# A change to a kernel

A Trainium2 kernel in raw Bass. Each change is traced through the code before it is run; then its result is given, and at the end why.

## The inputs

From the reference program:

~~~python
D_MODEL = 1024
BATCH = 1
SEQ = 512
DEPTH = 1
DEC_BATCH = 8
DEC_SEQ = 1
PAST_LEN = 2048
PAGE_SIZE = 128
HEAD_DIM = D_MODEL // 16
NSA_HEADS = 8
NSA_KV_HEADS = 2
NSA_GROUP = NSA_HEADS // NSA_KV_HEADS
MLSTM_HEADS = 4
POOL_GROUPS = 4
NSA_W = NSA_HEADS * HEAD_DIM
KV_W = NSA_KV_HEADS * HEAD_DIM
MLSTM_W = MLSTM_HEADS * HEAD_DIM
POOL_W = POOL_GROUPS * HEAD_DIM
MIX_W = NSA_W + MLSTM_W + POOL_W
IN_SPLITS = (NSA_W, 6 * KV_W, 3 * NSA_HEADS, 3 * MLSTM_W, 2 * MLSTM_HEADS, MLSTM_W, POOL_W)
IN_W = NSA_W + 6 * KV_W + 3 * NSA_HEADS + 3 * MLSTM_W + 2 * MLSTM_HEADS + MLSTM_W + POOL_W
CMP_STRIDE = 16
CMP_LEN = 2 * CMP_STRIDE
SLC_BLOCK = 64
SLC_RATIO = SLC_BLOCK // CMP_STRIDE
N_SEL = 16
WINDOW = 512
Q_BLOCK = 128
MLSTM_CHUNK = 64
POOL_WINDOWS = (2, 4, 8, 16)
POOL_STATE = 15
D_FF = 2816
FFN_CONV = 3
RMS_EPS = 1e-6
NEG = -1e30
FORCE = 1e6
kernel_name = 'hybrid_nsa_mlstm_pool_decoder_step'
~~~

The reference program's inputs, by name, type and shape:

~~~text
x_prompt: float32 [1, 512, 1024]
x_sample: float32 [8, 1, 1024]
cache_k: float32 [1, 160, 128, 2, 2, 64]
cache_v: float32 [1, 160, 128, 2, 2, 64]
cache_win_k: float32 [1, 8, 512, 2, 64]
cache_win_v: float32 [1, 8, 512, 2, 64]
state_mlstm_C: float32 [1, 8, 4, 64, 64]
state_mlstm_n: float32 [1, 8, 4, 64]
state_mlstm_m: float32 [1, 8, 4]
state_pool: float32 [1, 8, 15, 256]
state_ffn_conv: float32 [1, 8, 2, 5632]
page_table: int32 [8, 16]
c_prompt: float32 [1, 1024]
c_sample: float32 [8, 1024]
norm1_g: float32 [1, 1024]
norm2_g: float32 [1, 1024]
ada_w: float32 [1, 1024, 6144]
ada_b: float32 [1, 6144]
w_in: float32 [1, 1024, 2592]
nsa_cmp_pos: float32 [1, 2, 32, 64]
nsa_cmp_w: float32 [1, 2, 64, 64]
nsa_cmp_b: float32 [1, 2, 64]
mlstm_gate_b: float32 [1, 8]
pool_w: float32 [1, 4, 64, 64]
pool_scale: float32 [1, 256]
w_out: float32 [1, 1024, 1024]
ffn_w_up: float32 [1, 1024, 5632]
ffn_conv_w: float32 [1, 3, 5632]
ffn_conv_b: float32 [1, 5632]
ffn_w_down: float32 [1, 2816, 1024]
final_g: float32 [1024]
~~~

## The kernel

This version passes the check below. Parts that the changes do not touch are left out, as marked.

~~~python
from contextlib import ExitStack
import numpy as np
import concourse.bass as bass
from concourse import mybir
F32 = mybir.dt.float32
F32R = mybir.dt.float32r
I32 = mybir.dt.int32
ALU = mybir.AluOpType
ACT = mybir.ActivationFunctionType
AX = mybir.AxisListType.X
P = 128
D = 1024
KD = D // P
S = 512
NB = 8
T = S + NB
# ... lines 17 to 32 left out
EPS = 1e-6
(T_Q, T_KC, T_VC, T_KS, T_KW, T_MK, T_MQ, T_MO, T_PU, T_G, T_VS, T_VW, T_MV) = (0, 4, 5, 6, 7, 8, 10, 12, 14, 16, 17, 18, 19)
N_IN = 21
# ... lines 36 to 42 stand in the diff
def _layout(parts):
    at, out = 0, {}
    for name, n in parts:
# ... lines 46 to 48 left out
PAR, NPAR = _layout([("g1", 8), ("g2", 8), ("gf", 8), ("ada_b", 48), ("conv_w", 132), ("conv_b", 44), ("pool_s", 2),
                     ("wpos", 64), ("bk", 1), ("gate_b", 1), ("igb", 1), ("fgb", 1), ("c", 72),
                     ("cw", 256), ("bv", 128), ("pw", 256), ("mn", 64), ("mm", 1)])
CON, NCON = _layout([("ident", 128), ("ones", 128), ("mean", 128), ("cq", 128), ("ct", 128), ("cadd", 124), ("cmul", 124),
# ... lines 53 to 59 stand in the diff
        for j in range(half * FH, (half + 1) * FH):
            part2 += [("up", j, KD), ("up", FC + j, KD)]
        part2 += [(f"down{half}", m, FH) for m in range(KD)]
    return part1, part2
PART1, PART2 = plan()
N_A = 16 + N_IN
LATE = [("ada", t, KD) for t in range(40, 48)]
ITEMS = PART1 + PART2 + LATE
CHUNK0 = [sum(i[2] for i in ITEMS[:n]) for n in range(len(ITEMS) + 1)]
NSLOT = CHUNK0[-1] // KD
NMAIN = NSLOT - len(LATE)
SPLIT = [g for g in range(NMAIN) if g >= len(PART1) or PART1[g][0] == "in"]
PART2_AT = {(kind, t): m for m, (kind, t, _) in enumerate(PART2)}
def residuals(m):
    return sum(kind != "up" for kind, _, _ in PART2[:m + 1])
def last_up(j):
    return j % FH == FH - 1
def places():
    out = []
    for g in range(NSLOT):
        turn = (g - N_A) % (RAW + EXTRA)
# ... lines 81 to 87 stand in the diff
            out.append(("raw", (N_A + turn) % RAW))
        else:
            out.append(("raw", g % RAW))
    return out
TOKEN_ITEMS = [n for n, (kind, t, _) in enumerate(PART1) if kind == "in" and t >= N_FM]
PLACE = places()
BEFORE = [max((o for o in range(g) if PLACE[o] == PLACE[g]), default=None) for g in range(NSLOT)]
def events(first, last):
    soft = {9: "slc_exp", 18: "flip"}
    out, pend = [], []
    for n in range(first, last):
        kind, t, _ = PART1[n]
        out.append(("lin", n))
        out += pend
        pend = [("turn", n)] if kind == "ada" else []
        if n - N_A in soft:
            out.append(("soft", soft[n - N_A]))
        if (kind, t) == ("in", 3):
            pend.append(("q",))
        if kind == "in" and 4 <= t < 4 + 2 * NB:
            b = (t - 4) // 2
            out.append(("slc", b, t % 2))
            if t % 2:
                pend.append(("cmp", b))
                if b:
                    out.append(("blocks", b - 1))
            if (b, t % 2) == (NB - 1, 1):
# ... lines 115 to 125 stand in the diff
        def sb(name, shape, dt=F32):
            return ctx.enter_context(nc.sbuf_tensor(name, shape, dt))
        def sem(name):
            return ctx.enter_context(nc.semaphore(name))
        base = -(-nc.sbuf_base // 32) * 32
        arena = sb("arena", [P, 30210])
        def at(name, col, shape, dt=F32):
            return nc.alloc_sbuf_tensor_at(name, shape, dt, offset=base + 4 * col)
        mix = arena[:, 0:4160].rearrange("p (k n) -> p k n", k=KD)
        hR = at("hR", 4160, [P, 2, KD, T], F32R)
        fR = at("fR", 12480, [P, 2, FH, T], F32R)
# ... lines 137 to 143 stand in the diff
                  (big[:, 17 * T:17 * T + 2 * NPG * P], big[:, T_MK * T:T_MK * T + 2 * NPG * P])]
        x = sb("x", [P, KD, T])
        raw = sb("raw", [P, RAW, KD, P])
        wR = sb("wR", [P, 2, 2, KD, P], F32R)
# ... lines 148 to 152 left out
        mod = sb("mod", [P, 48, 9])
        sc = sb("sc", [P, KD, 32])
        sc2 = sb("sc2", [P, KD, 9])
        ab = sb("ab", [P, KD, 9])
        sq = sb("sq", [P, 2, T])
        rstd = sb("rstd", [P, T])
# ... lines 159 to 165 left out
        def lay(at, parts):
            out = []
            for n in parts:
# ... lines 169 to 180 stand in the diff
        tmpv = cst
        KEEP = 4160
        ctmp, kN, wj, dt_, wk, hN, r36, mro, hot = lay(KEEP, [1024, 1024, 1280, 1024, 256, 1024, 512, 512, HOT])
        mrow = arena[:, KEEP + 7168:KEEP + 8192].rearrange("p (a n) -> p a n", a=2)
        kN = kN.rearrange("p (t i n) -> p t i n", t=2, i=ST)
        dt_ = dt_.rearrange("p (a n) -> p a n", a=2)
        wj = (wj, arena[:, 0:1280])
        wk = [v.rearrange("p (j n) -> p j n", j=ST) for v in (wk, arena[:, 1280:1536])]
# ... lines 189 to 234 left out
        fold = sb("fold", [P, 32])
        place = arena[:, 28712:28896]
        strips = [slice(32 * j, 32 * j + 32) for j in range(4)]
# ... lines 238 to 240 left out
        ps = ctx.enter_context(nc.psum_tensor("ps", [P, 8, 512], F32))
        def con_(name, a=0, b=None, rows=P):
            at, n = CON[name]
            return con[0:rows, at + a:at + (n if b is None else b)]
        def par_(name, a=0, b=None, lo=0, hi=P):
            at, n = PAR[name]
            return par[lo:hi, at + a:at + (n if b is None else b)]
        ident = con_("ident")
        hr = [slice(0, HD), slice(HD, P)]
        x_landed, par_landed, con_landed = sem("x_landed"), sem("par_landed"), sem("con_landed")
        raw_landed = [sem(f"raw_landed{i}") for i in range(RAW)]
        early_landed = [sem(f"early_landed{i}") for i in range(EARLY_GROUP[-1] + 1)]
        extra_landed = [sem(f"extra_landed{i}") for i in range(EXTRA)]
        hi_ready, lo_ready = sem("hi_ready"), sem("lo_ready")
        slot_done = sem("slot_done")
        item_done = sem("item_done")
        tokens_done, tokens_evac = sem("tokens_done"), sem("tokens_evac")
        turn_done, turn_evac = sem("turn_done"), sem("turn_evac")
        h_hi, h_lo, hs_hi = sem("h_hi"), sem("h_lo"), sem("hs_hi")
        hot_landed, ltri_landed = sem("hot_landed"), sem("ltri_landed")
        f_ready, f_hi, f_lo = sem("f_ready"), sem("f_hi"), sem("f_lo")
# ... lines 262 to 267 left out
        rec_landed = sem("rec_landed")
        ffst_landed = sem("ffst_landed")
        memset_done = sem("memset_done")
# ... lines 271 to 277 stand in the diff
        qs_ready = sem("qs_ready")
        slc_scored, slc_evac = sem("slc_scored"), sem("slc_evac")
        comp_done, pooled_ready = sem("comp_done"), sem("pooled_ready")
        blocks_done, blocks_evac = sem("blocks_done"), sem("blocks_evac")
        cmp_scored, cmp_evac, sst_moved = sem("cmp_scored"), sem("cmp_evac"), [sem(f"sst_moved{i}") for i in range(2)]
        cwT_done, cwT_evac, wq_done, qw_ready, scm_ready = (sem("cwT_done"), sem("cwT_evac"), sem("wq_done"), sem("qw_ready"),
# ... lines 284 to 312 left out
        def item_ready(eng, n):
            c = CHUNK0[n + 1]
            if c % KD == 0:
                eng.wait_ge(slot_done, c // KD)
            else:
# ... lines 318 to 337 stand in the diff
        block = ctx.enter_context(nc.Block())
        @block.sync
        def _(sp):
            def load_slot(g):
                old = BEFORE[g]
                if old in SPLIT:
                    sp.wait_ge(lo_ready, SPLIT.index(old) + 1)
                elif old is not None:
                    sp.wait_ge(slot_done, old + 1)
                sp.dma_start(raw_slot(g), wst[g, :, :].rearrange("p (k n) -> p k n", k=KD)).then_inc(landed(g), 16)
# ... lines 348 to 351 left out
            def load_half(i):
# ... lines 353 to 356 left out
                for j, pg in enumerate(page_numbers(i)):
                    sp.dma_start(pages[:, s, j, :], cacheA[bass.ds(pg, 1), :, :].rearrange("a p n -> (a p) n"))\
                      .then_inc(cache_landed[s], 16)
            for k in range(KD):
                sp.dma_start(x[:, k, :], xT[:, k, :]).then_inc(x_landed, 16)
                if k == 1:
                    sp.dma_start(par[:, :], par_d).then_inc(par_landed, 16)
# ... lines 364 to 371 stand in the diff
            sp.wait_ge(comp_done, 2 * NB)
            sp.wait_ge(slc_scored, 2 * NB)
            for b in range(0, NB, 4):
                sp.dma_start(kwin[:, b:b + 4, :], winK[:, b:b + 4, :]).then_inc(win_landed, 16)
            sp.wait_ge(evac_act, N_A)
# ... lines 377 to 441 left out
            sp.wait_ge(h_hi, 2 * KD)
            sp.wait_ge(h_lo, 2 * KD)
# ... lines 444 to 446 left out
            with sp.Fori(0, rounds) as q:
                for s in range(RAW):
                    sp.wait_ge(lo_ready, q * RAW + (SPLIT.index(g0 + s - RAW) + 1))
                    sp.dma_start(raw[:, (g0 + s) % RAW, :, :],
                                 wst[bass.ds(q * RAW + (g0 + s), 1), :, :].rearrange("a p (k n) -> (a p) k n", k=KD))\
                      .then_inc(raw_landed[(g0 + s) % RAW], 16)
            for g in range(g0 + rounds * RAW, NMAIN):
                load_slot(g)
            sp.wait_ge(f_lo, FC)
# ... lines 456 to 464 left out
        def _(pool):
# ... lines 466 to 469 left out
            def value_products(h):
                b, s = h // 2, h % 2
                pool.wait_ge(cache_landed[s], 16 * HALF * (b + 1))
                if h:
                    pool.wait_ge(vmul_used, h)
                nc.gpsimd.tensor_tensor(tmpv.rearrange("p (a n j) -> p a n j", a=HALF, j=16),
                                        pages[:, s, :, 2 * P:3 * P].rearrange("p a (n j) -> p a n j", j=16),
                                        par_("wpos", 32, 48).unsqueeze(1).unsqueeze(1).broadcast_to([P, HALF, 8, 16]),
                                        ALU.mult).then_inc(vmul_ready, 1)
            chain = [0]
            def link(ins):
                chain[0] += 1
                ins.then_inc(pool_step, 1)
                pool.wait_ge(pool_step, chain[0])
            def pool_heads():
                for t in range(2):
# ... lines 486 to 500 left out
                    link(G.tensor_scalar(md[:, t, 16:S], md[:, t, 16:S], con_("rw", t, t + 1), None, ALU.mult))
                    link(G.tensor_tensor(md[:, t, 16:S], md[:, t, 16:S], pT[:, T_PU + t, 16:S], ALU.subtract))
# ... lines 503 to 507 left out
                            link(G.tensor_tensor(zsum[hr[g], t, :], zsum[hr[g], t, :], zs[hr[g], t, :, c], ALU.add))
                    link(G.tensor_scalar(zsum[:, t, :], zsum[:, t, :], con_("rw", t, t + 1), None, ALU.mult))
# ... lines 510 to 517 stand in the diff
                    pool.wait_ge(rec_landed, 32)
                    pool.wait_ge(mmix_ready, 1)
                    pool_heads()
                if i == N_IN + 2:
                    for v, (hq, b, r) in enumerate(UNITS):
# ... lines 523 to 529 stand in the diff
                nc.gpsimd.tensor_tensor(wR[:, i % 2, 1, :, :], raw[:, g % RAW, :, :], wR[:, i % 2, 0, :, :].bitcast(F32),
                                        ALU.subtract).then_inc(lo_ready, 1)
# ... lines 532 to 581 stand in the diff
                    n = ev[1]
                    if n >= 2:
# ... lines 584 to 591 stand in the diff
                    product(n)
                elif ev[0] == "turn":
                    n = ev[1]
                    pe.wait_ge(evac_act, n + 1)
                    if count["turn"] >= 2:
                        pe.wait_ge(turn_evac, count["turn"] - 1)
                    mm(ps[:, 2 * (n % 2) + 1, 0:9], turned(n, count["turn"]), fold[:, 0:9], start=True, stop=True).then_inc(turn_done, 1)
                    count["turn"] += 1
                elif ev[0] == "tokens":
                    n = ev[1]
                    pe.wait_ge(evac_act, n + 1)
# ... lines 603 to 606 left out
                elif ev[0] == "slc":
                    _, b, s = ev
                    pe.wait_ge(cache_landed[s], 16 * HALF * (b + 1))
                    pe.wait_ge(qs_ready, 1)
                    if count["slc"]:
                        pe.wait_ge(slc_evac, count["slc"])
# ... lines 613 to 624 left out
                elif ev == ("q",):
                    pe.wait_ge(qs_ready, 1)
                    pe.wait_ge(cwT_evac, 1)
                    mm(ps[:, 4, 256:256 + 64], kct[:, 0:P], qs[:, :, :], start=True, stop=True)
                    mm(ps[0:64, 4, 320:321], qs[:, :, :], par_("bk"), start=True, stop=True).then_inc(wq_done, 1)
# ... lines 630 to 640 left out
                elif ev[0] == "blocks":
# ... lines 642 to 646 left out
                    mm(ps[0:NCB, 5, 0:P], con_("ones", 0, NCB, 1), par_("bv", hi=1), start=False, stop=True)\
                        .then_inc(blocks_done, 1)
                elif ev[0] == "cmp":
                    b = ev[1]
                    pe.wait_ge(cmp_evac, b + 1)
                    mm(ps[0:64, 7, 0:NCB], place[:, 56 - 8 * b:120 - 8 * b], scs[:, b % 2, 0:NCB], start=(b == 0), stop=False)
                    mm(ps[0:64, 7, 0:NCB], place[:, 120 - 8 * b:184 - 8 * b], scs[:, b % 2, 1:NCB + 1], start=False, stop=(b == NB - 1))\
                        .then_inc(cmp_scored, 1)
            for ev in EVENTS_A:
# ... lines 656 to 662 stand in the diff
            for t in range(2):
                for i in range(ST):
                    last = nc.tensor.transpose(ps[:, 4 + t, i * P:(i + 1) * P], pT[:, T_MK + t, i * P:(i + 1) * P], ident)
            last.then_inc(kn_T, 1)
            for c, t in enumerate([T_MQ, T_MQ + 1, T_MK, T_MK + 1, T_G]):
# ... lines 668 to 675 left out
            mm(ps[0:NCP, 6, P:2 * P], con_("ones", 0, NCP, 1), par_("bv", hi=1), start=False, stop=True).then_inc(blocks_done, 1)
# ... lines 677 to 704 left out
            mm(ps[0:64, 6, 384 + NB:384 + 2 * NB], qs[:, :, :], sT[:, T_KW, :], start=True, stop=True).then_inc(snew_done, 1)
            def row_broadcast(hh):
# ... lines 707 to 710 left out
                mm(ps[:, 7, :], hot[0:4, hh * P:(hh + 1) * P], mro[0:4, :], start=True, stop=True).then_inc(bc_done, 1)
# ... lines 712 to 727 left out
            for q in range(21):
# ... lines 729 to 737 left out
                if q == 14:
                    pe.wait_ge(imp_in, 1)
                    pe.wait_ge(bc_evac, 4)
                    mm(ps[0:64, 7, 0:NCB], con_("grp", rows=64), scm[:, 0:NCB], start=True, stop=True).then_inc(imp_done, 1)
# ... lines 742 to 746 left out
                    last = nc.tensor.transpose(ps[:, 4 + t, i * P:(i + 1) * P], hN[:, i, t * P:(t + 1) * P], ident)
            last.then_inc(hT_done, 1)
            pe.wait_ge(wsc_evac, 2)
# ... lines 750 to 756 stand in the diff
                mm(ps[:, 4 + t, :], par_("pw", t * P, (t + 1) * P), md[:, t, :], start=True, stop=True)
                last = mm(ps[:, 6, t * NB:(t + 1) * NB], par_("pw", t * P, (t + 1) * P), mds[:, t, :], start=True, stop=True)
            last.then_inc(pool_mm, 1)
# ... lines 760 to 830 left out
            for m, (kind, t, _) in enumerate(PART2):
                if m >= 2:
                    old, ot, _ = PART2[m - 2]
# ... lines 834 to 838 left out
                if kind == "out" and t == KD - 1:
                    norm_total(1)
                    for i in range(len(LATE)):
                        raw_wait(pe, NMAIN + i)
# ... lines 843 to 851 left out
            norm_total(2)
        @block.scalar
        def _(act):
            A = nc.scalar.activation
            chain = [0]
            def link(ins):
                chain[0] += 1
                ins.then_inc(act_step, 1)
                act.wait_ge(act_step, chain[0])
# ... lines 861 to 877 stand in the diff
                g = SPLIT[i]
                raw_wait(act, g)
                if i >= 2:
# ... lines 881 to 887 stand in the diff
                    A(hR[:, 0, k, 0:S], sq[:, k % 2, 0:S], ACT.Identity, bias=mod[:, shift + k, 0:1]).then_inc(h_hi, 1)
            nc.scalar.preload_act_table_set("natural_log_exp_and_others")
            act.wait_ge(par_landed, 16)
            A(sc2[:, :, :], par_("c").rearrange("p (k n) -> p k n", k=KD), ACT.Exp, scale=-1.0).then_inc(silu_exp, 1)
            act.wait_ge(cwT_done, 1)
            A(kct[:, 0:P], ps[:, 6, 0:P], ACT.Identity).then_inc(cwT_evac, 1)
# ... lines 894 to 900 stand in the diff
                    act.wait_ge(turn_done, count["turn"] + 1)
# ... lines 902 to 916 stand in the diff
                        if n >= N_A and n in BEFORE:
                            load_weights(BEFORE.index(n))
                        if count["ada"] >= 2:
                            act.wait_ge(turn_done, count["ada"] - 1)
                        A(turned(n, count["ada"]), ps[:, 2 * (n % 2), 0:P], ACT.Identity).then_inc(evac_act, 1)
                        count["ada"] += 1
                        return
                    scale = SCALE if T_MK <= t < T_MK + 2 else 1.0
                    two = ps[:, 2 * (n % 2):2 * (n % 2) + 2, 0:TH]
                    if t < N_FM:
                        A(sT[:, t, :], two[:, 1, TH - NB:TH], ACT.Identity, scale=scale)
                        A(pT[:, t, :].rearrange("p (a n) -> p a n", a=2), two, ACT.Identity, scale=SCALE if t < T_KC else scale)\
                            .then_inc(evac_act, 1)
                    else:
                        if TOKEN_ITEMS.index(n) >= 2:
                            act.wait_ge(tokens_done, TOKEN_ITEMS.index(n) - 1)
                        A(sq[:, n % 2, :].rearrange("p (a n) -> p a n", a=2), two, ACT.Identity).then_inc(evac_act, 1)
                    if t == 3:
                        act.wait_ge(evac_act, n + 1)
# ... lines 936 to 940 left out
                elif ev[0] == "tokens":
                    n = ev[1]
                    t = PART1[n][1]
                    act.wait_ge(tokens_done, TOKEN_ITEMS.index(n) + 1)
# ... lines 945 to 947 left out
                    if t < T_MV:
                        A(vn[:, :, (t - T_VS) * P:(t - T_VS + 1) * P], one.rearrange("p (i n) -> p i n", i=ST),
                          ACT.Identity).then_inc(tokens_evac, 1)
                    else:
# ... lines 952 to 954 left out
                        A(vm[:, :, 2 * (t - T_MV):2 * (t - T_MV) + 2, 0:HD], v, ACT.Identity).then_inc(tokens_evac, 1)
                elif ev[0] == "slc":
                    _, b, s = ev
                    count["slc"] += 1
                    act.wait_ge(slc_scored, count["slc"])
# ... lines 960 to 962 left out
                    A(sst[:, at:at + 256], ps[:, 6, s * 256:s * 256 + 256], ACT.Identity).then_inc(slc_evac, 1)
                    if s:
                        if b >= 2:
                            act.wait_ge(cmp_scored, b - 1)
                        A(scs[:, b % 2, :], ps[:, 4, b % 2 * P:b % 2 * P + P], ACT.Identity).then_inc(cmp_evac, 1)
                        act.wait_ge(slc_evac, 2 * b + 2)
                        for j in range(4):
                            r = 32 * j + b % 4 * 8
                            act.dma_start(sall[8 * b:8 * b + 8, 0:2048].rearrange("p (s j n) -> p s j n", s=2, j=4)[:, :, j, :],
                                          sst[r:r + 8, b % 2 * S:b % 2 * S + S].rearrange("p (s n) -> p s n", s=2)).then_inc(sst_moved[b % 2], 16)
                elif ev[0] == "blocks":
                    act.wait_ge(blocks_done, ev[1] + 1)
                    A(vc[0:NCB, ev[1], :], ps[0:NCB, 5, 0:P], ACT.Identity).then_inc(blocks_evac, 1)
                elif ev == ("cmp", NB - 1):
                    act.wait_ge(cmp_scored, NB)
                    A(scm[:, 0:NCB], ps[0:64, 7, 0:NCB], ACT.Identity, bias=ssx[:, 14:15]).then_inc(scm_ready, 1)
# ... lines 979 to 985 stand in the diff
                act.wait_ge(moved, 64 * NB // 2)
            act.wait_ge(pooled_ready, NB + 1)
            for t in range(2):
                last = A(kN[:, t, :, :], ps[:, 4 + t, :].rearrange("p (i n) -> p i n", i=ST), ACT.Identity)
            last.then_inc(kn_evac, 1)
            act.wait_ge(sn_T, 1)
            A(sn[0:NB, 0:512], ps[0:NB, 0, :], ACT.Identity)
            last = A(sn[0:NB, 6 * P:7 * P], ps[0:NB, 1, 0:P], ACT.Identity)
# ... lines 994 to 999 left out
            A(vcp[0:NCP, :], ps[0:NCP, 6, P:2 * P], ACT.Identity).then_inc(blocks_evac, 1)
            act.wait_ge(az_ready, 1)
            link(A(lfo[0:4, :], lfo[0:4, :], ACT.Exp, scale=-1.0))
            A(lfo[0:4, :], lfo[0:4, :], ACT.Ln, bias=1.0).then_inc(ln_ready, 1)
            for q in range(2):
                act.wait_ge(wsc_done, q + 1)
                A(sst[:, q * S:(q + 1) * S], ps[:, 2, :], ACT.Identity).then_inc(wsc_evac, 1)
                act.wait_ge(wsc_evac, q + 1)
                for j in range(4):
                    b = 4 * q + j
                    act.dma_start(swin[8 * b:8 * b + 8, 0:S], sst[40 * j:40 * j + 8, q * S:(q + 1) * S]).then_inc(w_moved, 16)
# ... lines 1011 to 1015 left out
            for q in range(16):
# ... lines 1017 to 1019 left out
                for head in ([0] if q == 0 else [hh + 1] if j == 2 and hh < 3 else []):
                    act.wait_ge(bc_done, head + 1)
                    A(mrow[:, head % 2, :], ps[:, 7, :], ACT.Identity).then_inc(bc_evac, 1)
# ... lines 1023 to 1028 left out
                if q == 11:
# ... lines 1030 to 1032 left out
                    A(scm[:, 0:NCB], scm[:, 0:NCB], ACT.Exp, bias=ssx[:, 1:2], scale=SCALE, accum_out=ssx[:, 2:3]).then_inc(sx_out, 1)
                if q == 13:
                    act.wait_ge(sx_in, 2)
                    A(swin[0:64, 0:T], swin[0:64, 0:T], ACT.Exp, bias=ssx[:, 4:5], scale=SCALE, accum_out=ssx[:, 5:6]).then_inc(sx_out, 1)
                if q == 14:
                    act.wait_ge(saz_ready, 1)
                    link(A(mv[:, 4:5], mv[:, 4:5], ACT.Exp, scale=-1.0))
                    A(mv[:, 4:5], mv[:, 4:5], ACT.Ln, bias=1.0).then_inc(sln_ready, 1)
# ... lines 1041 to 1055 left out
            for k in range(NU + 3):
                if k >= 3:
# ... lines 1058 to 1062 left out
                    A(prT[:, v % 2, :, 0:n], ps[:, 4:6, 0:n], ACT.Identity).then_inc(pt_act, 1)
                if k < NU:
# ... lines 1065 to 1068 left out
                    for g in range(2):
                        last = A(pr[k % 3][:, g, 0:n], ps[:, 2 * (k % 2) + g, 0:n], ACT.Exp,
                                 bias=nmx[:, k % 2, g:g + 1], accum_out=sm[:, k % 2, g:g + 1])
                    last.then_inc(p_exp, 1)
            N2 = len(PART1)
            for k in range(KD):
                if k == 0:
                    act.wait_ge(mix_ready, 1)
                A(hR[:, 0, k, :], mix[:, k, :], ACT.Identity).then_inc(h_hi, 1)
            nhi = N_IN + 2
            def f_high(j):
                act.wait_ge(f_ready, j + 1)
                if j == FH:
                    act.wait_ge(evac_dve, residuals(PART2_AT["down0", KD - 1]))
                A(fR[:, 0, j % FH, :], yab[:, 1, :], ACT.Identity).then_inc(f_hi, 1)
            for m, (kind, t, _) in enumerate(PART2):
# ... lines 1085 to 1094 left out
                if kind == "out":
                    act.wait_ge(x_ready, t + 1)
                    squares(1, t)
                    if t == KD - 1:
# ... lines 1099 to 1102 left out
                        A(lateT.rearrange("p (a n) -> p a n", a=2), ps[:, 6:8, :], ACT.Identity).then_inc(late_evac, 1)
                elif kind == "up":
# ... lines 1105 to 1112 left out
                    if b == 1 and j:
                        act.wait_ge(f_lo, j)
                    if v == 0:
                        act.wait_ge(zero_done, 1)
                    A(zb[:, b, 2:T + 2].rearrange("p (a n) -> p a n", a=2), ps[:, 2 * (n % 2):2 * (n % 2) + 2, 0:TH],
                      ACT.Identity).then_inc(y_ready, 1)
                    act.wait_ge(y_ready, 2 * v + 1)
                    A(yab[:, b, :], zb[:, b, 2:T + 2], ACT.Identity, bias=par_("conv_b", t, t + 1),
                      scale=par_("conv_w", 3 * t + 2, 3 * t + 3)).then_inc(y_ready, 1)
# ... lines 1122 to 1140 left out
        def _(dve):
            V = nc.vector
            chain = [0]
            def link(ins):
                chain[0] += 1
                ins.then_inc(dve_step, 1)
                dve.wait_ge(dve_step, chain[0])
            def root(n):
                dve.wait_ge(root_ready, n + 1)
# ... lines 1150 to 1156 stand in the diff
                link(V.tensor_tensor(sc2[:, :, 0:NB], x[:, :, S:T], rstd[:, S:T].unsqueeze(1).broadcast_to([P, KD, NB]), ALU.mult))
                link(V.tensor_tensor(sc2[:, :, 0:NB], sc2[:, :, 0:NB], ab[:, :, 1:9], ALU.mult))
                V.tensor_tensor(sc2[:, :, 0:NB], sc2[:, :, 0:NB], mod[:, shift:shift + KD, 1:9], ALU.add).then_inc(h_sample, 1)
                for k in range(KD + 1):
                    if k < KD:
# ... lines 1162 to 1168 stand in the diff
                        V.scalar_tensor_tensor(hR[:, 1, k - 1, 0:S], sq[:, (k - 1) % 2, 0:S], mod[:, shift + k - 1, 0:1],
                                               hR[:, 0, k - 1, 0:S].bitcast(F32), ALU.add, ALU.subtract)\
                            .then_inc(h_lo, 1)
                        dve.wait_ge(h_lo, n * 2 * KD + k)
            def half_sums(h):
                b, s = h // 2, h % 2
                dve.wait_ge(vmul_ready, h + 1)
                V.tensor_reduce(poolA.rearrange("p k n -> p (k n)")[:, 64 * s:64 * s + 64], tmpv.rearrange("p (n j) -> p n j", j=16),
# ... lines 1177 to 1201 left out
            link(V.memset(sc[:, :, :], 0.0))
            link(V.memset(place[:, :], 0.0))
            dve.wait_ge(silu_exp, 1)
            link(V.tensor_scalar(sc2[:, :, :], sc2[:, :, :], 1.0, None, ALU.add))
            link(V.reciprocal(sc2[:, :, :], sc2[:, :, :]))
            dve.wait_ge(con_landed, 16)
            link(V.tensor_reduce(fold[:, :], ident.rearrange("p (j c) -> p c j", j=4), AX, ALU.add))
# ... lines 1209 to 1219 stand in the diff
                    half_sums(h)
                if b >= 2:
                    dve.wait_ge(blocks_done, b - 1)
                V.tensor_tensor(pooled[:, b % 2, 0:NCB], poolA.rearrange("p k n -> p (k n)")[:, 0:NCB],
                                poolB.rearrange("p k n -> p (k n)")[:, 1:NCB + 1], ALU.add).then_inc(pooled_ready, 1)
                dve.wait_ge(pooled_ready, b + 1)
            dve.wait_ge(evac_act, N_A)
# ... lines 1227 to 1230 left out
            V.tensor_tensor(pooled[:, :, 0:NCP], poolA[:, :, 0:NCP], poolB[:, :, 1:NCP + 1], ALU.add).then_inc(pooled_ready, 1)
# ... lines 1232 to 1293 left out
                link(V.tensor_tensor(mv[:, 2:3], mv[:, 1:2], par_("mm"), ALU.add))
# ... lines 1295 to 1427 left out
            for k in range(NU + 5):
                if k < NU:
                    hq, i, r = UNITS[k]
                    two = ps[:, 2 * (k % 2):2 * (k % 2) + 2, :]
# ... lines 1432 to 1434 left out
                    V.tensor_reduce(nmx[:, k % 2, :], two[:, :, 0:(i + 1) * P], AX, ALU.max, negate=True).then_inc(mx_ready, 1)
# ... lines 1436 to 1474 left out
            for k in range(KD):
                dve.wait_ge(h_hi, KD + k + 1)
                V.tensor_tensor(hR[:, 1, k, :], mix[:, k, :], hR[:, 0, k, :].bitcast(F32), ALU.subtract).then_inc(h_lo, 1)
            def residual(m, gate, done):
                kind, t, _ = PART2[m]
# ... lines 1480 to 1493 left out
            def f_low(j):
                dve.wait_ge(f_hi, j + 1)
                V.tensor_tensor(fR[:, 1, j % FH, :], yab[:, 1, :], fR[:, 0, j % FH, :].bitcast(F32), ALU.subtract).then_inc(f_lo, 1)
# ... lines 1497 to 1569 left out
def _stream(w):
    ada, w_in, w_out, up, down = (np.asarray(w[n])[0] for n in ("ada_w", "w_in", "w_out", "ffn_w_up", "ffn_w_down"))
# ... lines 1572 to 1578 left out
    src = {"ada": _chunks(ada), "in": _chunks(cols), "out": _chunks(rows), "up": _chunks(up), "down": _chunks(down)}
# ... lines 1580 to 1617 left out
    put("mm", np.tile(np.asarray(w["state_mlstm_m"])[0].T.reshape(32, 1), (4, 1)))
    return p
def kernel(**w):
# ... lines 1621 to 1664 left out
    new = lambda a, b: np.stack([a, b], axis=1)
# ... lines 1666 to 1681 left out
~~~

## The check

Each version is built for the chip and then run in the instruction-level simulator with its race detector on. The run must end, and the outputs must be finite and agree with the reference within bounds. A version can fail by a data race, a semaphore race, a deadlock, NaN or inf, wrong values, a read of memory that it has not written, or a refusal by the build. The simulator fills memory that was never written with NaN and refuses most reads of bytes that still belong to an earlier tile.

## Change 1, to the kernel above

~~~diff
--- before.py
+++ after.py
@@ -36,7 +36,7 @@
 N_FM = 17
 TH = T // 2
 EARLY = 16
-EARLY_GROUP = [0, 1, 2, 2, 3, 3, 3, 3, 4, 4, 4, 4, 5, 5, 5, 5]
+EARLY_GROUP = [i // 4 for i in range(EARLY)]
 EXTRA = 3
 RAW = 3
 FH = FC // 2
@@ -53,7 +53,7 @@
                      ("rw", 2), ("rcnt", 32), ("grp", 64), ("newm", 8)])
 HOT = 4 * P
 def plan():
-    part1 = [("ada", t, KD) for t in range(16)] + [("in", t, KD) for t in range(N_IN)]
+    part1 = [("ada", t + s, KD) for c in range(4) for t in (8 + 2 * c, 2 * c) for s in range(2)] + [("in", t, KD) for t in range(N_IN)]
     part1 += [("ada", t, KD) for t in range(16, 40)]
     part2 = [("out", m, KD) for m in range(KD)]
     for half in range(2):
@@ -81,7 +81,7 @@
         if g < EARLY:
             out.append(("early", g))
         elif g >= NMAIN:
-            out.append(("early", g - NMAIN))
+            out.append(("late", g - NMAIN))
         elif N_A <= g < len(PART1) and turn >= RAW:
             out.append(("extra", turn - RAW))
         elif N_A <= g < len(PART1):
@@ -115,11 +115,8 @@
                 pend.append(("blocks", b))
         if kind == "in" and t >= N_FM:
             pend.append(("tokens", n))
-        if n == 15:
-            out += pend
-            pend = []
     return out + pend
-EVENTS_A, EVENTS_B = events(0, N_A), events(N_A, len(PART1))
+EVENTS_A, EVENTS_B = events(18, N_A), events(N_A, len(PART1))
 def trunk_kernel(nc, xT, wst, par_d, con_d, hot_d, ltri_d, pt_d, cacheA, cacheV, winK, winV, mC, mst, plst, ffst,
                  o_y, o_fm, o_vn, o_st, o_snv, o_wk, o_wv, o_C, o_m, o_pool, o_sC, o_sn, o_sm, o_spool, o_ffp, o_ffs):
     with ExitStack() as ctx:
@@ -137,7 +134,8 @@
         big = arena[:, 12480:27464]
         pT = big[:, 0:17 * T].rearrange("p (t n) -> p t n", t=17)
         pages = big[:, 17 * T:17 * T + 2 * HALF * 384].rearrange("p (s j n) -> p s j n", s=2, j=HALF)
-        early = [v[:, g * D:(g + 1) * D] for v in (big, arena[:, 4160:12480]) for g in range(EARLY // 2)]
+        early = [arena[:, 0:D], arena[:, D:2 * D]] + [big[:, g * D:(g + 1) * D] for g in (12, 13, 8, 9, 10, 11, 4, 5, 6, 7, 0, 1, 2, 3)]
+        late = [big[:, g * D:(g + 1) * D] for g in range(len(LATE))]
         extra = [arena[:, 4160 + at:4160 + at + D] for at in (1024, 2048, 6144)]
         kwin = big[:, 17 * T:17 * T + NB * S].rearrange("p (b n) -> p b n", b=NB)
         vpages = [v.rearrange("p (s j n) -> p s j n", s=2, j=NPG) for v in
@@ -169,12 +167,12 @@
                 out.append(arena[:, at:at + n])
                 at += n
             return out
-        qw, poolA, poolB, scs, modn, sst = lay(0, [17 * P - 112, P, P, 2 * P, 256, 1024])
+        qw, poolA, poolB, scs, _, sst = lay(0, [17 * P - 112, P, P, 2 * P, 256, 1024])
         tmp = qw[:, 0:S]
         scs = scs.rearrange("p (a n) -> p a n", a=2)
         poolA = poolA.rearrange("p (k n) -> p k n", k=2)
         poolB = poolB.rearrange("p (k n) -> p k n", k=2)
-        modn = modn.rearrange("p (a n) -> p a n", a=2)
+        modw = sst.rearrange("p (a n) -> p a n", a=2)
         sn, gN, cout, smr, cst = lay(27464, [1152, 96, 260, 214, 1024])
         gN = gN.rearrange("p (i n) -> p i n", i=ST)
         cout = cout.rearrange("p (h n) -> p h n", h=4)
@@ -271,7 +269,8 @@
         early_out, state_out, end_out = sem("early_out"), sem("state_out"), sem("end_out")
         late_done, late_evac, late_turned = sem("late_done"), sem("late_evac"), sem("late_turned")
         sum_ready, total_done = sem("sum_ready"), sem("total_done")
-        sq_ready, sq_used, root_ready = sem("sq_ready"), sem("sq_used"), sem("root_ready")
+        sq_ready, root_ready = sem("sq_ready"), sem("root_ready")
+        group_turned, mod_ready = sem("group_turned"), sem("mod_ready")
         eps_ready, silu_exp, silu_ready = sem("eps_ready"), sem("silu_exp"), sem("silu_ready")
         xn_ready, h_sample = sem("xn_ready"), sem("h_sample")
         evac_act, evac_dve = sem("evac_act"), sem("evac_dve")
@@ -318,20 +317,22 @@
                 eng.wait_ge(item_done, sum(CHUNK0[i + 1] % KD != 0 for i in range(n + 1)))
         def raw_slot(g):
             kind, i = PLACE[g]
-            return raw[:, i] if kind == "raw" else (early if kind == "early" else extra)[i].rearrange("p (k n) -> p k n", k=KD)
+            return raw[:, i] if kind == "raw" else {"early": early, "extra": extra, "late": late}[kind][i].rearrange("p (k n) -> p k n", k=KD)
         def landed(g):
             kind, i = PLACE[g]
-            if kind == "early":
+            if kind in ("early", "late"):
                 return early_landed[EARLY_GROUP[i]]
             return {"raw": raw_landed, "extra": extra_landed}[kind][i]
         def raw_wait(eng, g):
             kind, i = PLACE[g]
-            shared = EARLY_GROUP.count(EARLY_GROUP[i]) if kind == "early" else 1
-            eng.wait_ge(landed(g), 16 * shared * PLACE[:g + 1].count(PLACE[g]))
+            if kind in ("early", "late"):
+                eng.wait_ge(landed(g), 64 if kind == "early" else 128)
+            else:
+                eng.wait_ge(landed(g), 16 * PLACE[:g + 1].count(PLACE[g]))
         def windows_moved(eng):
             eng.wait_ge(w_moved, 16 * NB)
         def turned(n, i):
-            return modn[:, i % 2, :] if n < 16 else sq[:, i % 2, 0:P]
+            return sq[:, i % 2, 0:P]
         NE = 2 * NB
         UNITS = [(hq, i, r) for hq in range(G) for i in range(ST) for r in range(2)]
         OFF = [0, 512, 896, 1152]
@@ -364,8 +365,10 @@
                     sp.dma_start(con[:, :], con_d).then_inc(con_landed, 16)
             sp.wait_ge(table_landed, 16)
             half = 0
-            for g in range(N_A + RAW):
+            for g in [*range(8), 16, 17, *range(8, 16), *range(18, N_A + RAW)]:
                 load_slot(g)
+                if g == 18:
+                    sp.wait_ge(slot_done, 8)
                 if g in (18, 19) or (half >= 2 and half < 2 * NB and g >= half + 22):
                     load_half(half)
                     half += 1
@@ -510,8 +513,7 @@
                     last = G.tensor_tensor(mds[:, t, :], zsum[:, t, :], sT[:, T_PU + t, :], ALU.subtract)
                 last.then_inc(pool_ready, 1)
             pool.wait_ge(par_landed, 16)
-            value_products(0)
-            half = 1
+            half = 0
             for i, g in enumerate(SPLIT):
                 if i == N_IN:
                     pool.wait_ge(con_landed, 16)
@@ -523,7 +525,7 @@
                         pool.wait_ge(fac_ready, v + 1)
                         nc.gpsimd.tensor_scalar(pr[v % 3][:, 1, 0:(b + 1) * P], pr[v % 3][:, 1, 0:(b + 1) * P], fac[:, v % 2, 1:2], None, ALU.mult)\
                             .then_inc(p_pool, 1)
-                if i == 3 or (7 <= i < N_IN):
+                if i in (2, 3) or (7 <= i < N_IN):
                     value_products(half)
                     half += 1
                 pool.wait_ge(hi_ready, i + 1)
@@ -532,50 +534,81 @@
         @block.tensor
         def _(pe):
             mm = nc.tensor.matmul
-            def norm_sum(k):
-                pe.wait_ge(sq_ready, k + 1)
-                mm(ps[:, 4, 0:TH], con_("mean"), sq[:, k % 2, 0:TH], start=(k == 0), stop=(k == KD - 1))
-                mm(ps[:, 5, 0:TH], con_("mean"), sq[:, k % 2, TH:T], start=(k == 0), stop=(k == KD - 1)).then_inc(sq_used, 1)
             def norm_total(n):
-                pe.wait_ge(sum_ready, n * (KD - 1))
+                pe.wait_ge(sum_ready, (n + 1) * (KD - 1))
                 mm(ps[:, 4, 0:TH], con_("mean"), rstd[:, 0:TH], start=True, stop=True)
                 mm(ps[:, 5, 0:TH], con_("mean"), rstd[:, TH:T], start=True, stop=True).then_inc(total_done, 1)
             PASSES = [(0, 0), (0, 1), (1, 0)]
+            def chunk(n, j):
+                kind, t, chunks = ITEMS[n]
+                a = 2 * (n % 2)
+                g, k = (CHUNK0[n] + j) // KD, (CHUNK0[n] + j) % KD
+                i = SPLIT.index(g)
+                if j == 0 or k == 0:
+                    pe.wait_ge(lo_ready, i + 1)
+                if (kind, t) in (("in", 0), ("out", 0), ("up", 0)):
+                    v = ("in", "out", "up").index(kind)
+                    pe.wait_ge(h_hi, v * KD + j + 1)
+                    pe.wait_ge(h_lo, v * KD + j + 1)
+                if kind in ("down0", "down1") and t == 0:
+                    pe.wait_ge(f_lo, FH * (kind == "down1") + j + 1)
+                src = fR if kind[:4] == "down" else hR
+                for q, (wp, hp) in enumerate(PASSES):
+                    for half in range(2):
+                        last = mm(ps[:, a + half, 0:TH], wR[:, i % 2, wp, k, :], src[:, hp, j, half * TH:(half + 1) * TH],
+                                  start=(j == 0 and q == 0), stop=(j == chunks - 1 and q == 2))
+                if k == KD - 1:
+                    last.then_inc(slot_done, 1)
+                elif j == chunks - 1:
+                    last.then_inc(item_done, 1)
             def product(n):
                 kind, t, chunks = ITEMS[n]
-                a = 2 * (n % 2)
                 if kind == "ada":
                     raw_wait(pe, n)
                     for k in range(KD):
-                        last = mm(ps[strips[k % 4], a, 0:P], sc[:, k, :], raw_slot(n)[:, k, :], start=(k < 4), stop=(k >= 4))
+                        last = mm(ps[strips[k % 4], 2 * (n % 2), 0:P], sc[:, k, :], raw_slot(n)[:, k, :], start=(k < 4), stop=(k >= 4))
                     last.then_inc(slot_done, 1)
                     return
                 for j in range(chunks):
-                    g, k = (CHUNK0[n] + j) // KD, (CHUNK0[n] + j) % KD
-                    i = SPLIT.index(g)
-                    if j == 0 or k == 0:
-                        pe.wait_ge(lo_ready, i + 1)
-                    if (kind, t) in (("in", 0), ("out", 0), ("up", 0)):
-                        v = ("in", "out", "up").index(kind)
-                        pe.wait_ge(h_hi, v * KD + j + 1)
-                        pe.wait_ge(h_lo, v * KD + j + 1)
-                    if kind in ("down0", "down1") and t == 0:
-                        pe.wait_ge(f_lo, FH * (kind == "down1") + j + 1)
-                    src = fR if kind[:4] == "down" else hR
-                    for q, (wp, hp) in enumerate(PASSES):
-                        for half in range(2):
-                            last = mm(ps[:, a + half, 0:TH], wR[:, i % 2, wp, k, :], src[:, hp, j, half * TH:(half + 1) * TH],
-                                      start=(j == 0 and q == 0), stop=(j == chunks - 1 and q == 2))
-                    if k == KD - 1:
-                        last.then_inc(slot_done, 1)
-                    elif j == chunks - 1:
-                        last.then_inc(item_done, 1)
+                    chunk(n, j)
+            def group_products(c):
+                raw_wait(pe, 4 * c)
+                for i in range(4):
+                    for k in range(KD):
+                        last = mm(ps[strips[k % 4], 6 + c % 2, i * P:(i + 1) * P], sc[:, k, :], raw_slot(4 * c + i)[:, k, :],
+                                  start=(k < 4), stop=(k >= 4))
+                last.then_inc(slot_done, 4)
+            def group_turns(c):
+                pe.wait_ge(evac_act, 4 * c + 4)
+                if c >= 2:
+                    pe.wait_ge(mod_ready, c - 1)
+                for i in range(4):
+                    last = mm(ps[:, 4 + c % 2, 264 + i * 9:273 + i * 9], modw[:, c % 2, i * P:(i + 1) * P], fold[:, 0:9], start=True, stop=True)
+                last.then_inc(group_turned, 1)
             pe.wait_ge(con_landed, 16)
             pe.wait_ge(par_landed, 16)
             nc.tensor.transpose(ps[:, 6, 0:P], par_("cw", 0, P), ident).then_inc(cwT_done, 1)
-            for k in range(KD):
-                norm_sum(k)
             pe.wait_ge(silu_ready, 1)
+            group_products(0)
+            norm_total(0)
+            pe.wait_ge(root_ready, 1)
+            group_turns(0)
+            group_products(1)
+            group_turns(1)
+            for j in range(2):
+                chunk(16, j)
+                chunk(17, j)
+            group_products(2)
+            for j in range(2, 4):
+                chunk(16, j)
+                chunk(17, j)
+                if j == 2:
+                    group_turns(2)
+            group_products(3)
+            group_turns(3)
+            for j in range(4, KD):
+                chunk(16, j)
+                chunk(17, j)
             count = {"slc": 0, "turn": 0}
             def step(ev):
                 if ev[0] == "lin":
@@ -584,8 +617,6 @@
                         pe.wait_ge(evac_act, n - 1)
                         if n - 2 in TOKEN_ITEMS:
                             pe.wait_ge(tokens_evac, TOKEN_ITEMS.index(n - 2) + 1)
-                        if PART1[n - 2][0] == "ada" and PART1[n][0] == "in":
-                            pe.wait_ge(turn_evac, sum(i[0] == "ada" for i in PART1[:n - 1]))
                     if n == N_A + 1:
                         pe.wait_ge(pcx_ready, 1)
                         pe.wait_ge(cout_ready, 1)
@@ -656,7 +687,6 @@
                 step(ev)
             pe.wait_ge(evac_act, N_A)
             pe.wait_ge(tokens_evac, len(TOKEN_ITEMS))
-            pe.wait_ge(turn_evac, 16)
             pe.wait_ge(blocks_evac, NB)
             pe.wait_ge(cmp_evac, NB)
             pe.wait_ge(slc_evac, NE)
@@ -750,7 +780,7 @@
             for ev in EVENTS_B:
                 step(ev)
             pe.wait_ge(evac_act, len(PART1))
-            pe.wait_ge(turn_evac, 40)
+            pe.wait_ge(turn_evac, 24)
             pe.wait_ge(spT_evac, 1)
             pe.wait_ge(pool_ready, 1)
             for t in range(2):
@@ -861,17 +891,13 @@
             def load_weights(g):
                 act.dma_start(raw_slot(g), wst[g, :, :].rearrange("p (k n) -> p k n", k=KD)).then_inc(landed(g), 16)
             def squares(n, k):
-                if n == 0 and k >= 2:
-                    act.wait_ge(sq_used, k - 1)
-                if n and k >= 3:
-                    act.wait_ge(sum_ready, (n - 1) * (KD - 1) + k - 2)
-                A(rstd[:, :] if n and k == 0 else sq[:, k % 2, :], x[:, k, :], ACT.Square).then_inc(sq_ready, 1)
+                if k >= 3:
+                    act.wait_ge(sum_ready, n * (KD - 1) + k - 2)
+                A(rstd[:, :] if k == 0 else sq[:, k % 2, :], x[:, k, :], ACT.Square).then_inc(sq_ready, 1)
             def root(n):
                 if n == 0:
                     act.wait_ge(eps_ready, 1)
-                    act.wait_ge(sq_used, KD)
-                else:
-                    act.wait_ge(total_done, n)
+                act.wait_ge(total_done, n + 1)
                 link(A(rstd[:, :].rearrange("p (a n) -> p a n", a=2), ps[:, 4:6, 0:TH], ACT.Ln, bias=eps[:, :]))
                 A(rstd[:, :], rstd[:, :], ACT.Exp, scale=-0.5).then_inc(root_ready, 1)
             def hi(i):
@@ -881,7 +907,7 @@
                     act.wait_ge(slot_done, SPLIT[i - 2] + 1)
                 A(wR[:, i % 2, 0, :, :], raw[:, g % RAW, :, :], ACT.Identity).then_inc(hi_ready, 1)
             def normed(n, shift):
-                act.wait_ge(h_sample, n + 1)
+                act.wait_ge(h_sample, 5)
                 A(hR[:, 0, :, S:T], sc2[:, :, 0:NB], ACT.Identity).then_inc(hs_hi, 1)
                 for k in range(KD):
                     act.wait_ge(xn_ready, n * KD + k + 1)
@@ -894,7 +920,28 @@
             for k in range(KD):
                 act.wait_ge(x_landed, 16 * KD)
                 squares(0, k)
+            def group_read(c):
+                act.wait_ge(slot_done, 4 * c + 4)
+                if c >= 2:
+                    act.wait_ge(group_turned, c - 1)
+                A(modw[:, c % 2, :], ps[:, 6 + c % 2, :], ACT.Identity).then_inc(evac_act, 4)
+            def group_high(c):
+                act.wait_ge(h_sample, c + 1)
+                A(hR[:, 0, 2 * c:2 * c + 2, S:T], sc2[:, 2 * c:2 * c + 2, 0:NB], ACT.Identity).then_inc(hs_hi, 1)
+                for k in (2 * c, 2 * c + 1):
+                    act.wait_ge(xn_ready, k + 1)
+                    A(hR[:, 0, k, 0:S], sq[:, k % 2, 0:S], ACT.Identity, bias=mod[:, k, 0:1]).then_inc(h_hi, 1)
+            group_read(0)
             root(0)
+            group_read(1)
+            group_high(0)
+            hi(0)
+            hi(1)
+            group_high(1)
+            group_read(2)
+            group_high(2)
+            group_read(3)
+            group_high(3)
             count = {"slc": 0, "ada": 0, "turn": 0}
             def step(ev):
                 if ev[0] == "turn":
@@ -902,15 +949,11 @@
                     t = PART1[ev[1]][1]
                     A(mod[:, t, :], ps[:, 2 * (ev[1] % 2) + 1, 0:9], ACT.Identity, bias=par_("ada_b", t, t + 1)).then_inc(turn_evac, 1)
                     count["turn"] += 1
-                    if t == 15:
-                        hi(0)
-                        act.wait_ge(turn_evac, 16)
-                        normed(0, 0)
                     return
                 if ev[0] == "lin":
                     n = ev[1]
                     kind, t, _ = PART1[n]
-                    if kind == "in" and n < SPLIT[-1] and SPLIT.index(n) + 1 < N_IN:
+                    if kind == "in" and n > 16 and SPLIT.index(n) + 1 < N_IN:
                         hi(SPLIT.index(n) + 1)
                     item_ready(act, n)
                     if kind == "ada":
@@ -979,7 +1022,7 @@
                 elif ev == ("soft", "slc_exp"):
                     act.wait_ge(sx_in, 3)
                     A(sall[:, :], sall[:, :], ACT.Exp, bias=ssx[:, 7:8], scale=SCALE, accum_out=ssx[:, 8:9]).then_inc(sx_out, 1)
-            for ev in EVENTS_A:
+            for ev in [("lin", 16), ("lin", 17)] + EVENTS_A:
                 step(ev)
             act.wait_ge(kn_T, 1)
             for moved in sst_moved:
@@ -1150,7 +1193,7 @@
             def add_squares(n, k):
                 dve.wait_ge(sq_ready, n * KD + k + 1)
                 V.tensor_tensor(rstd[:, :], rstd[:, :], sq[:, k % 2, :], ALU.add).then_inc(sum_ready, 1)
-                dve.wait_ge(sum_ready, (n - 1) * (KD - 1) + k)
+                dve.wait_ge(sum_ready, n * (KD - 1) + k)
             def normed(n, gain, scale, shift):
                 link(V.scalar_tensor_tensor(ab[:, :, :], mod[:, scale:scale + KD, :], 1.0,
                                             par_(gain).unsqueeze(2).broadcast_to([P, KD, 9]), ALU.add, ALU.mult))
@@ -1162,7 +1205,7 @@
                         V.scalar_tensor_tensor(sq[:, k % 2, 0:S], x[:, k, 0:S], ab[:, k, 0:1], rstd[:, 0:S], ALU.mult, ALU.mult)\
                             .then_inc(xn_ready, 1)
                     if k == 0:
-                        dve.wait_ge(hs_hi, n + 1)
+                        dve.wait_ge(hs_hi, 5)
                         link(V.tensor_tensor(hR[:, 1, :, S:T], sc2[:, :, 0:NB], hR[:, 0, :, S:T].bitcast(F32), ALU.subtract))
                     else:
                         dve.wait_ge(h_hi, n * 2 * KD + k)
@@ -1209,11 +1252,42 @@
             V.tensor_copy(place[:, 56:64], fold[:, 0:8])
             V.tensor_copy(place[:, 120:128], fold[:, 8:16])
             V.tensor_tensor(sc[:, :, 0:9], sc2[:, :, :], par_("c").rearrange("p (k n) -> p k n", k=KD), ALU.mult).then_inc(silu_ready, 1)
+            for k in range(1, KD):
+                add_squares(0, k)
+            def group_mod(c):
+                dve.wait_ge(group_turned, c + 1)
+                new = ps[:, 4 + c % 2, 264:300].rearrange("p (t c) -> p t c", c=9)
+                for i, t in enumerate((8 + 2 * c, 2 * c)):
+                    last = V.tensor_tensor(mod[:, t:t + 2, :], new[:, 2 * i:2 * i + 2, :],
+                                           par_("ada_b", t, t + 2).unsqueeze(2).broadcast_to([P, 2, 9]), ALU.add)
+                last.then_inc(mod_ready, 1)
+                dve.wait_ge(mod_ready, c + 1)
+                two = slice(2 * c, 2 * c + 2)
+                link(V.scalar_tensor_tensor(ab[:, two, :], mod[:, 8 + 2 * c:10 + 2 * c, :], 1.0,
+                                            par_("g1", 2 * c, 2 * c + 2).unsqueeze(2).broadcast_to([P, 2, 9]), ALU.add, ALU.mult))
+            def group_normed(c):
+                two = slice(2 * c, 2 * c + 2)
+                link(V.tensor_tensor(sc2[:, two, 0:NB], x[:, two, S:T], rstd[:, S:T].unsqueeze(1).broadcast_to([P, 2, NB]), ALU.mult))
+                link(V.tensor_tensor(sc2[:, two, 0:NB], sc2[:, two, 0:NB], ab[:, two, 1:9], ALU.mult))
+                V.tensor_tensor(sc2[:, two, 0:NB], sc2[:, two, 0:NB], mod[:, two, 1:9], ALU.add).then_inc(h_sample, 1)
+                for k in (2 * c, 2 * c + 1):
+                    V.scalar_tensor_tensor(sq[:, k % 2, 0:S], x[:, k, 0:S], ab[:, k, 0:1], rstd[:, 0:S], ALU.mult, ALU.mult)\
+                        .then_inc(xn_ready, 1)
+                dve.wait_ge(hs_hi, c + 1)
+                link(V.tensor_tensor(hR[:, 1, two, S:T], sc2[:, two, 0:NB], hR[:, 0, two, S:T].bitcast(F32), ALU.subtract))
+                for k in (2 * c, 2 * c + 1):
+                    dve.wait_ge(h_hi, k + 1)
+                    V.scalar_tensor_tensor(hR[:, 1, k, 0:S], sq[:, k % 2, 0:S], mod[:, k, 0:1], hR[:, 0, k, 0:S].bitcast(F32),
+                                           ALU.add, ALU.subtract).then_inc(h_lo, 1)
+                    dve.wait_ge(h_lo, k + 1)
+            dve.wait_ge(x_landed, 16 * KD)
+            group_mod(0)
             root(0)
+            group_normed(0)
+            for c in range(1, 4):
+                group_mod(c)
+                group_normed(c)
             half_sums(0)
-            dve.wait_ge(turn_evac, 16)
-            dve.wait_ge(x_landed, 16 * KD)
-            normed(0, "g1", 8, 0)
             sample_query()
             for b in range(NB):
                 for h in range(2 * b + (b == 0), 2 * b + 2):
~~~

### Trace

1. The hunks in order.
- `EARLY_GROUP`: four groups of four, semaphores `early_landed[0..3]`.
- `plan()`: ada order 8,9,0,1,10,11,2,3,...
- `places()`: the last 8 slots become "late".
- `events`: A starts at 18 and the flush at n=15 goes.
- `early` maps to new arena columns, `late` to the same columns of `big` as before; `modw` is a view of `sst`.
- New `group_turned`, `mod_ready`; `sq_used` is gone.
- `raw_slot`, `landed`, `raw_wait`, `turned` follow.
- SP: load order, and a wait `slot_done` 8.
- Pool: `value_products(0)` moves to i=2.
- PE: `norm_sum` goes; `norm_total(0)`, `group_products` (banks 6, 7), `group_turns` (banks 4, 5) and interleaved `chunk` for items 16, 17 (banks 0-3) come; `turn_evac` 24.
- ACT: `squares`, `root`, `normed` counts, `group_read`, `group_high`.
- DVE: `add_squares(0,k)`, `group_mod`, `group_normed`.

2. Do the landing counts hold? Each early group has four DMAs, 4·16 = 64. Late slots 0..7 use groups 0 and 1 again, reaching 128. `raw_wait` asks 64 and 128. Both are full totals, so partial completions cannot satisfy them.

3. Do the relocated early slots collide with anything? Slots 0,1 lie at columns 0..2048, inside `qw` (0..2064). Slots 2,3 are big 12,13 and 4..7 are big 8..11, columns 8192..14336 of `big`. `pages` begins at 17·520 = 8840 and so overlaps only slots of groups 0 and 1. SP issues slot 18, then `sp.wait_ge(slot_done, 8)`, before `load_half(0)`. `group_products(0)` and `(1)` each add 4 on their last matmul, and matmuls complete in order. `pT` is first written after `item_ready(act, 16)`, slot_done 17, past group 3. Closed.

4. Does `modw` clash with `sst`? `sst` is at 2832..3856, clear of slots 0,1. Its slc evacuation needs PE work issued after `group_turns(3)`. Inside the phase, `group_read(2)` waits `group_turned` 1. Closed.

5. Does the norm hand-off hold? Square 0 goes to `rstd`, 1 to sq[1], 2 to sq[0]; square 3 waits `sum_ready` 1, square 7 waits 5. DVE's adds wait `sq_ready` 2..8. PE's `norm_total(0)` waits 7; for n=1 it waits 14. `root(0)` waits `total_done` 1, and PE's bank 4 turn waits `root_ready` 1. DVE's adds follow `silu_ready`, which depends on ACT's earlier exp only. No cycle.

6. Banks 4 and 5 in turns: `group_turns(2)` waits `mod_ready` 1, group 3 waits 2. The DVE reads precede those increments. `group_normed` waits `h_lo` k+1 before sq[k%2] is reused. `h_sample` and `hs_hi` count 1..4, and the later `normed` asks 5. Consistent.

7. Items 16, 17: PE waits `lo_ready` 1 and 2, `h_hi`/`h_lo` j+1 for item 16. ACT runs `hi(0)`, `hi(1)` after `group_high(0)`. `slot_done` becomes 16, 17, 18. `lin` 18 waits `evac_act` 17 = 16 + item 16. Pool half products: i=2,3 and 7..20 make 16. Turn counts restart at 0 and total 24. Other `turn_evac` waits in omitted lines cannot be checked.

8. Accumulation in bank 6: matmuls k=0..3 start in the four quadrants and k=4..7 add. The next i restarts flags in those quadrants, but the former columns are complete. The Trainium skill's PSUM page says the clear touches bits, not data, so the sums survive.

9. Reuse of banks 6 and 7 across groups: `group_products(2)` (bank 6) follows PE's earlier wait `evac_act` 4, and `(3)` (bank 7) follows 8. What about the first use? PE writes `nc.tensor.transpose(ps[:, 6, 0:P], par_("cw", 0, P), ident).then_inc(cwT_done, 1)`, then waits `silu_ready`, then `group_products(0)` waits `early_landed[0]` 64 and writes `ps[strips[k % 4], 6, 0:P]` and on.

10. The reader of the transpose is ACT: `act.wait_ge(cwT_done, 1)`, `A(kct[:, 0:P], ps[:, 6, 0:P], ACT.Identity).then_inc(cwT_evac, 1)`. Does `silu_ready` imply that read finished? ACT's silu exp, which raises `silu_exp`, stands before the `kct` copy. DVE waits `silu_exp`, does the add, reciprocal, fold and product, and raises `silu_ready`; the printed lines from that wait to the increment contain no `cwT_evac`. The early DMAs are behind `table_landed`, not behind ACT's copy.

11. Did something removed carry this order? The old PE ran `norm_sum(k)`, waiting `sq_ready` 1..8. ACT's squares come after the `kct` copy in its queue. The old ada products also used banks 0 and 2. The new first wait that follows the copy is `norm_total(0)`'s `sum_ready` 7, after `group_products(0)`. The only printed `cwT_evac` wait is in event "q", much later.

12. So the matmuls may overwrite columns 0:128 of bank 6 while or before ACT reads them. In practice the silu chain and the slot DMAs probably take longer, so values may come out right, but nothing orders the pair. The PSUM page requires engines to be guarded by bank and quadrant; this pair has all four quadrants in common.

13. Other risk: `then_inc(..., 4)` on compute instructions. The skill overview describes compute increments by 1; whether a larger one is refused is not shown, so it stays a small build risk. No deadlock or uninitialised read appeared. The unordered bank 6 pair exists on every schedule and comes near the start, so a race report is the forecast.

Verdict before the run: it fails with a data race (chance of passing: 18 in 100).

### Result

The version failed with a data race.

~~~text
PsumBankConflict: PSUM bank conflict (core 0): PE WRITE(ps) and the earlier Activation READ(ps) both use PSUM bank 6, partitions 0-31, and nothing orders them: the earlier instruction is Activation instruction #2 and engine PE is only synchronized with Activation instructions through #1.
Prior Instruction I-9540 : ACT Activation wait:S[cwT_done]>=1 out=[dt.float32@kct_set:[[128, 128], [1, 128]]] in=[dt.float32@ps_set+3072:[[4096, 128], [1, 128]], 0, 1, 0] func=ActivationFunctionType.Identity  update:S[cwT_evac]++1
Current Instruction I-2606 :  PE Matmult wait:S[early_landed0]>=64 out=[dt.float32@ps_set+3072:[[4096, 32], [1, 128]]] in=[dt.float32@arena_set:[[30210, 128], [1, 128]], dt.float32@sc_set:[[256, 128], [1, 32]]] start_tensor_calc=True stop_tensor_calc=False tile_size=(128, 32) tile_position=(0, 0) 
~~~

## Trying a fix

Steps 9 to 12 found it. I-9540 is the `kct` copy reading `ps[:, 6, 0:P]`. I-2606 is the first matmul of `group_products(0)`, waiting only for `early_landed0` 64. A repair can make PE wait for `cwT_evac` 1 before that call; bank 7 has no such earlier reader.

~~~diff
--- before.py
+++ after.py
@@ -590,4 +590,5 @@
             nc.tensor.transpose(ps[:, 6, 0:P], par_("cw", 0, P), ident).then_inc(cwT_done, 1)
             pe.wait_ge(silu_ready, 1)
+            pe.wait_ge(cwT_evac, 1)
             group_products(0)
             norm_total(0)
~~~

The copy that raises `cwT_evac` needs only `cwT_done`, which PE raises first, so the wait closes the pair without a cycle. Group 2 meets bank 6 only after `evac_act` 4, and group 3 meets bank 7 after 8. The old wait in event "q" still holds with count 1. What remains is a fault hidden behind this one, most likely a `turn_evac` count or a late load in left-out lines. Chance of passing: 81 in 100.

The patched version passed the check.

The run confirms that ordering PE behind the `kct` copy clears the report; the patched version was not run on a chip. The wait cures the fault and adds no needless order, giving up only the chance to start `group_products(0)` during the copy. "needs only `cwT_done`" is too narrow: ACT also passes `act.wait_ge(par_landed, 16)` first, still without a cycle. The fear of a hidden `turn_evac` or late-load fault was a guess at left-out lines; none showed.

## Why change 1 failed

The deciding rule is in the Trainium skill's PSUM page: two engines that use one bank and quadrant must be ordered. Before the change, `norm_sum(k)` waited on `sq_ready`, raised by ACT squares queued behind the copy, and the ada products wrote banks 0 and 2.

On a chip an overlap would raise `PSUM_COLLISION` or spoil `kct`. Whether timing makes them overlap is not run.

The trace in hindsight. The forecast before the first run was right. Steps 9 to 12 decided it.

Step 5 is too narrow where it says that `silu_ready` depends on ACT's earlier exp only: DVE also passes `dve.wait_ge(con_landed, 16)` before it raises `silu_ready`. That is a load, so there is still no cycle.

Step 7 left `turn_evac` waits in omitted lines open, and step 13 doubted `then_inc` by 4. The build accepted the increment, and the patched version passed with both, which settles them for this check.

To carry over. When a change gives one engine a new or earlier access to a PSUM bank and quadrant that another engine also uses, check that a wait, direct or through other engines, orders the two exact instructions; a removed block, here the `norm_sum` waits on `sq_ready`, may have carried the order.
